# A change to a kernel

A Trainium2 kernel in raw Bass. Each change is traced through the code before it is run; then its result is given, and at the end why.

## The inputs

From the reference program:

~~~python
D_MODEL = 1024
BATCH = 1
SEQ = 256
DEPTH = 2
HEAD_DIM = 64
N_HEADS = D_MODEL // HEAD_DIM
SB_HEADS = N_HEADS // 4
DIL_HEADS = N_HEADS - SB_HEADS
DIL_PATTERNS = ((128, 1), (512, 4), (2048, 16))
DIL_GROUP_HEADS = DIL_HEADS // len(DIL_PATTERNS)
OUT_WIDTH = (SB_HEADS + DIL_GROUP_HEADS) * HEAD_DIM
BLOCK = 128
N_BUCKETS = 32
MAX_DISTANCE = 2048
D_FF = 2816
RWKV_HEAD = 64
RWKV_HEADS = D_MODEL // RWKV_HEAD
D_DECAY_LORA = 64
D_AAA_LORA = 64
D_GATE_LORA = 160
NORM_EPS = 1e-6
GN_EPS = 64e-5
NEG_INF = -1e30
N_EVEN = (DEPTH + 1) // 2
N_ODD = DEPTH // 2
D_PLE = 256
D_POOL = 512
D_CONV = D_MODEL - D_POOL
POOL_WINDOWS = (2, 4, 8, 16)
N_POOL_GROUPS = len(POOL_WINDOWS)
POOL_GROUP_DIM = D_POOL // N_POOL_GROUPS
CONV_WIDTH = 31
D_IN_PROJ = D_POOL + 2 * D_CONV
D_FF_DENSE = 2816
N_EXPERTS = 8
TOP_K = 2
D_FF_EXPERT = 3584
N_DENSE = (DEPTH + 1) // 2
N_MOE = DEPTH // 2
DEEPNORM_ALPHA = (2.0 * DEPTH) ** 0.25
DEEPNORM_BETA = (8.0 * DEPTH) ** -0.25
def setup_inputs(seed=0):
    out = dict(first_inputs(seed))
    for name, value in second_inputs(seed + 1).items():
        if name != "x":
            out[name + "_2"] = value
    return out
def setup_inputs(seed=0):
    import zlib
    import numpy as np
    out = dict(_drawn_inputs(seed))
    spreads = {}
    factors = {'attn_q_norm': 7.901,
     'attn_k_norm': 7.716,
     'rw_w1': 8.0,
     'rw_w2': 8.0,
     'rw_a2': 2.903,
     'rw_kk': 80.579,
     'rw_lnx_b': 8.0,
     'pool_scale_2': 23.347,
     'conv_b_2': 6.582,
     'conv_ln_g_2': 27.573,
     'conv_ln_b_2': 29.994}
    for name, (base, spread) in spreads.items():
        noise = np.random.default_rng([zlib.crc32(name.encode()), seed]).standard_normal(out[name].shape)
        drawn = base * np.exp(spread * noise) if base else spread * noise
        out[name] = __import__('jax').numpy.asarray(drawn.astype(out[name].dtype))
    for name, factor in factors.items():
        out[name] = (out[name] * factor).astype(out[name].dtype)
    return out
~~~

## The kernel

This version passes the check below. Parts that the changes do not touch are left out, as marked.

~~~python
from contextlib import ExitStack
import numpy as np
import concourse.bass as bass
from concourse import mybir
F32 = mybir.dt.float32
F32R = mybir.dt.float32r
ALU = mybir.AluOpType
ACT = mybir.ActivationFunctionType
AX_X = mybir.AxisListType.X
P = 128
D = 1024
T = 256
KT = D // P
# ... lines 14 to 17 left out
CHUNK = 256
UNIT = KT * CHUNK
HEAD = 64
# ... lines 21 to 33 left out
POOL_WINDOWS = (2, 4, 8, 16)
# ... lines 35 to 67 left out
N_LOGIT = P + 2 * P
def constant_arrays():
    row, col = np.arange(P)[:, None], np.arange(P)[None, :]
    c = np.zeros((P, N_CONST), np.float32)
    def put(name, value):
        at = CONST_AT[name]
# ... lines 74 to 86 left out
    before = (row < col).astype(np.float32)
    stick = np.concatenate([before, np.ones((P, P), np.float32), before], axis=1)
# ... lines 89 to 95 left out
    dil = np.concatenate(dil, axis=1)
# ... lines 97 to 101 left out
    rw = np.tile(np.concatenate(rw, axis=1).astype(np.float32), (2, 1))
    t = np.arange(T)
    count = np.stack([1.0 / np.minimum(t + 1.0, w) for w in POOL_WINDOWS]).astype(np.float32)
    count = np.broadcast_to(count.reshape(1, -1), (P, 4 * T))
    pick = np.zeros((N_EXPERTS, N_EXPERTS, P), np.float32)
    pick[np.arange(N_EXPERTS), np.arange(N_EXPERTS), :] = 1.0
    return {"consts": c, "stick_mask": stick, "dilated_mask": dil, "rwkv_masks": rw,
            "moe_tables": np.concatenate([(row < col).astype(np.float32), np.broadcast_to(col, (P, P)).astype(np.float32)],
                                         axis=1),
            "inverse_count": np.ascontiguousarray(count), "expert_rows": pick.reshape(N_EXPERTS, -1)}
# ... lines 112 to 115 left out
def stream_order():
# ... lines 117 to 119 left out
    def ffn(gate, up, down, first, n, before_last=None):
        for i in range(n + 1):
            if i < n:
                order.extend([(gate, first + i, True), (up, first + i, True)])
# ... lines 124 to 127 left out
    n_ffn, n_expert = D_FF // CHUNK, D_FF_EXPERT // CHUNK
# ... lines 129 to 133 left out
    for name, i in (("lora_in", 0), ("rw_wk", 0), ("lora_out", 0), ("gate_in", 0), ("rw_wr", 0), ("rw_wv", 0),
                    ("rw_wk", 1), ("gate_out", 0), ("rw_wr", 1), ("rw_wv", 1)):
# ... lines 136 to 160 left out
class Track:
    def __init__(self, semaphore):
        self.semaphore, self.value, self.count, self.counted = semaphore, {}, 0, False
    def step(self, name):
        self.count += 1
        if self.counted:
            assert self.value[name] == self.count, (name, self.value[name], self.count)
        else:
            assert name not in self.value, name
            self.value[name] = self.count
        return self.semaphore, 1
    def at(self, name):
        return self.semaphore, self.value[name] if self.counted else 1
    def recount(self):
        self.count, self.counted = 0, True
# ... lines 176 to 187 left out
class Kernel:
    def __init__(self, nc, ctx, dram, out):
# ... lines 190 to 212 left out
        at = nc.sbuf_base
        self.xn = sb("normed_T", KT * T)
        other_hi = nc.alloc_sbuf_tensor_at("other_source_hi", [P, KT * T], F32R, offset=at)
        at = nc.sbuf_base
# ... lines 217 to 229 left out
        self.bank = [ctx.enter_context(nc.psum_tensor(f"bank{i}", [P, 512], F32)) for i in range(8)]
        more = [self.arena[:, MORE_RAW_AT + i * UNIT:MORE_RAW_AT + (i + 1) * UNIT] for i in range(MORE_SLOTS)]
        mixes = [self.arena[:, at * UNIT:(at + 1) * UNIT] for _, _, at in AFTER_MIXES.values()]
# ... lines 233 to 235 left out
        self.raw_taken = track("raw_unit_taken")
# ... lines 237 to 251 left out
        self.rw_mm, self.rw_act, self.rw_dve = track("rwkv_lora_done"), track("rwkv_evicted"), track("rwkv_mixed")
# ... lines 253 to 272 left out
        self.unit = {(name, i): n for n, (name, i, _) in enumerate(stream)}
        self.halves = [(n, s) for n, (_, _, split) in enumerate(stream) if split for s in range(2)]
# ... lines 275 to 280 left out
    def place_units(self):
        first = min(n for n, (name, _, _) in enumerate(self.stream) if name.startswith("exp_"))
        self.first_wide = first
        turn = [RAW_SLOTS + i for i in range(MORE_SLOTS)] + [(first - len(AFTER_MIXES) + i) % RAW_SLOTS for i in range(RAW_SLOTS)]
        self.slot, self.landing, self.before = [], [], []
        held = [[] for _ in self.raw_slots]
        placed = 0
        for n, (name, i, _) in enumerate(self.stream):
            if (name, i) in AFTER_MIXES:
                slot = RAW_SLOTS + MORE_SLOTS + list(AFTER_MIXES).index((name, i))
# ... lines 291 to 298 left out
        one = Uncounted()
# ... lines 300 to 309 left out
        at = CONST_AT[name]
# ... lines 311 to 313 left out
    def raw_unit(self, name, i, rows=P, cols=UNIT):
        return self.raw_slots[self.slot[self.unit[name, i]]][0:rows, 0:cols]
    def weights(self, j):
        at = slice((j % HALVES) * HALF, (j % HALVES + 1) * HALF)
# ... lines 318 to 325 left out
def ahead(k, name, i, part, done, most=HALVES):
    n = k.unit[name, i]
    if part is None:
        before = [j for j, (m, _) in enumerate(k.halves) if m < n]
# ... lines 330 to 354 left out
def mm(k, dst, lhsT, rhs, start, stop, shared=False):
    return k.pe.matmul(dst, lhsT, rhs, start=start, stop=stop, skip_group_check=shared)
def mm3(k, dst, w, at, src, src_at, start, stop, shared, moving_weights=False):
    for i, (a, b) in enumerate(((0, 0), (0, 1), (1, 0))):
        lhsT, rhs = (src[b][:, src_at], w[a][:, at]) if moving_weights else (w[a][:, at], src[b][:, src_at])
        ins = mm(k, dst, lhsT, rhs, start and i == 0, stop and i == 2, shared)
# ... lines 361 to 378 left out
        ins = mm(k, k.bank[bank][:, 0:T], k.con("ones"), blk(k.sq, i), i == 0, i == n_k - 1)
# ... lines 380 to 394 left out
        ins = mm(k, k.bank[bank][:, 0:T], k.con("ones"), blk(z, i), i == 0, i == n_k - 1)
# ... lines 396 to 420 left out
def norm_rows(k, f):
    at = ROWS_AT[f]
    return k.arena[:, at:at + D], k.arena[:, at + D:at + 2 * D]
def norm_rows_load(k, f):
    at, (name, layer) = ROWS_AT[f], f
    k.act.dma_start(k.arena[:, at:at + 2 * D], k.dram["norm_rows"][2 * layer + NORMS.index(name)])\
        .then_inc(k.rows_landed[NORMS.index(name)], 16)
# ... lines 428 to 437 left out
def token_norm_vector(k, f, z, centred, ready, by_halves=False):
    n = TokenNorm(k)
    gain, _ = norm_rows(k, f)
# ... lines 441 to 446 left out
    def scale(q):
        tt, c = divmod(q, 2)
# ... lines 449 to 457 left out
    k.dve.wait_ge(k.rows_landed[NORMS.index(f[0])], 16 * (f[1] + 1))
# ... lines 459 to 487 left out
def token_norm_tensor(k, f, centred, banks):
    n = TokenNorm(k)
    for c in range(2):
        for tt in range(TT):
            k.pe.wait_ge(*k.normed.at((f, "centred", 2 * tt + c)))
            k.pe.wait_ge(*k.normed.at((f, "spread", tt)))
            for pair in (2 * c, 2 * c + 1):
                if f[0] == "ln2" and tt == 0 and pair % 2:
                    k.pe.wait_ge(*k.normed.at((f, "centred", 2 + c)))
                for k2 in range(2):
                    at = tt * D + (2 * pair + k2) * P
# ... lines 499 to 513 left out
def norm_to_x_vector(k, f, centred, order=(0, 1, 2, 3)):
    n = TokenNorm(k)
    _, bias = norm_rows(k, f)
    for q in order:
        tt, c = divmod(q, 2)
# ... lines 519 to 534 left out
    for kt, at in tiles:
# ... lines 536 to 538 left out
    for kt, at in tiles:
        ins = mm(k, bank[:, 0:T], w[1][:, at], ffn_source(k, 0, kt), False, kt == KT - 1, True)
# ... lines 541 to 543 left out
def ffn_tensor(k, f, tr, names, first, n, late=False):
    gate_name, up_name, down_name = names
    for i in range(n):
        banks = unit_banks(k, i)
        for part, name in ((0, gate_name), (1, up_name)):
            for s in range(2):
                j = k.half[name, first + i, s]
                k.pe.wait_ge(k.w_hi_ready, j + 1)
                for b in range(2):
# ... lines 553 to 556 left out
                    tiles = [(s * KT // 2 + k4, slice(k4 * CHUNK + b * P, k4 * CHUNK + (b + 1) * P)) for k4 in range(KT // 2)]
# ... lines 558 to 578 left out
def down_tokens_tensor(k, f, tr, name, first, i, n, with_x=False):
    for b in range(2):
# ... lines 581 to 588 left out
        for q in range(4):
            tt, c = divmod(q, 2)
            at = (2 * (i % 2) + b) * T + tt * P
            ins = mm3(k, k.bank[q][:, :], k.weights(j), slice(c * WIDE, (c + 1) * WIDE), k.hidden, slice(at, at + P),
                      i == 0 and b == 0 and not with_x, False, True, True)
        ins.then_inc(k.w_read, 1)
def last_down_tokens_tensor(k, f, tr, name, u, i):
# ... lines 596 to 598 left out
    for q in range(4):
        tt, c = divmod(q, 2)
        for b in range(2):
            at = (2 * (i % 2) + b) * T + tt * P
            ins = mm3(k, k.bank[q][:, :], k.weights(halves[b]), slice(c * WIDE, (c + 1) * WIDE), k.hidden, slice(at, at + P),
                      False, b == 1, True, True)
        ins.then_inc(*tr.down.step((f, q)))
def down_tensor(k, f, tr, name, first, i, n):
    for b in range(2):
# ... lines 608 to 612 left out
        for c in range(KT):
            at = (2 * (i % 2) + b) * T
            ins = mm3(k, k.bank[c // 2][:, (c % 2) * T:(c % 2 + 1) * T], k.weights(j), slice(c * P, (c + 1) * P),
                      k.hidden, slice(at, at + T), i == 0 and b == 0 and c % 2 == 0, i == n - 1 and b == 1, True)
# ... lines 617 to 619 left out
def ffn_scalar(k, f, tr, names, first, n, late=False):
    gate_name, up_name, down_name = names
    def silus(i):
        for b in range(2):
            piece = blk(k.act_buf, 2 * (i % 2) + b)
            k.act.wait_ge(*tr.hidden.at((f, i, b, "gate" if late else "gate_sum")))
            k.act.activation(piece, piece, ACT.Silu).then_inc(*tr.gates.step((f, i, b, "silu")))
    def low(i, b, tile, part):
        bank = unit_banks(k, i)[b][part]
        k.act.copy(blk(tile, 2 * (i % 2) + b), bank[:, T:2 * T]).then_inc(*tr.gates.step((f, i, b, ("gate", "up")[part])))
    for i in range(n):
# ... lines 631 to 642 left out
        if first_late:
            root_scalar(k, f, 7, D, "eps_rms")
# ... lines 645 to 658 left out
def ffn_vector(k, f, tr, names, first, n, late=False):
# ... lines 660 to 664 left out
    def total(i, b, tile, part, name):
        piece = blk(tile, 2 * (i % 2) + b)
        k.dve.wait_ge(*tr.gates.at((f, i, b, ("gate", "up")[part])))
        k.dve.tensor_tensor(piece, piece, unit_banks(k, i)[b][part][:, 0:T], ALU.add)\
            .then_inc(*tr.hidden.step((f, i, b, name)))
    for i in range(n):
# ... lines 671 to 674 left out
        if late and i > 0:
            for b in range(2):
                rooted(i, b, k.act_buf, "gate_sum", "gate")
# ... lines 678 to 680 left out
        if late and i == 0:
            root_vector(k, f)
            for b in range(2):
                rooted(i, b, k.act_buf, "gate_sum", "gate")
# ... lines 685 to 719 left out
FFN_UNITS = D_FF // CHUNK
EXPERT_UNITS = D_FF_EXPERT // CHUNK
# ... lines 722 to 748 left out
        if residual is not None and i in (0, KT // 2):
# ... lines 750 to 769 left out
def project_tensor(k, name, i, bank, fill=None, tokens_first=False, between=None, blocks=1):
    for s in range(2):
        jh = k.half[name, i, s]
        k.pe.wait_ge(k.w_ready, jh + 1)
        for j in range(2):
            for k4 in range(KT // 2):
# ... lines 776 to 778 left out
                at, src_at = slice(k4 * CHUNK + j * P, k4 * CHUNK + (j + 1) * P), slice(kt * T, (kt + 1) * T)
                if tokens_first:
                    at = slice(k4 * CHUNK, (k4 + 1) * CHUNK)
                    src_at = slice(kt * T + j * P, kt * T + (j + 1) * P)
# ... lines 783 to 791 left out
        at = 3 * A
# ... lines 793 to 824 left out
def attention_tensor(k):
    a = AttentionTiles(k)
    for i in range(12):
# ... lines 828 to 840 left out
        for u in NORM_AFTER.get(i, ()):
# ... lines 842 to 869 left out
def attention_out_tensor(k, u, s, blocks):
# ... lines 871 to 873 left out
    at = slice((MERGED_AT + 2 * u + s) * T, (MERGED_AT + 2 * u + s + 1) * T)
    for c in blocks:
        ins = mm3(k, k.bank[OUT_BANKS[c // 2]][:, (c % 2) * T:(c % 2 + 1) * T], k.weights(j), slice(c * P, (c + 1) * P),
# ... lines 877 to 882 left out
    bank = k.bank[SUMS_BANK]
# ... lines 884 to 886 left out
        ins = mm(k, bank[:, T + tt:T + tt + 1], k.sq[:, tt * P:(tt + 1) * P], k.con("ones")[:, 0:1], True, True)
    ins.then_inc(*k.norm_sums.step(("attn", "square")))
def stick_scores_tensor(k, a, h):
    rows, block, bank = slice(HEAD * (h % 2), HEAD * (h % 2) + HEAD), h // 2, k.bank[h]
# ... lines 891 to 893 left out
    mm(k, bank[:, 0:T], a.K[rows, block * T:block * T + P], a.Q[rows, block * T:(block + 1) * T], True, False, True)
    mm(k, bank[:, T:N_LOGIT], a.K[rows, block * T + P:(block + 1) * T], a.Q[rows, block * T + P:(block + 1) * T],
       False, False, True).then_inc(*k.at_mm.step(("stick", h)))
def stick_sums_tensor(k, a, h):
    bank, plus, between = k.bank[h], a.slot[h][:, N_LOGIT:2 * N_LOGIT], a.slot[h][:, 2 * N_LOGIT:3 * N_LOGIT]
# ... lines 899 to 904 left out
def stick_values_tensor(k, a, h):
    rows, bank, wt = slice(HEAD * (h % 2), HEAD * (h % 2) + HEAD), k.bank[h], a.slot[h][:, 3 * N_LOGIT:4 * N_LOGIT]
    k.pe.wait_ge(*k.at_act.at(("unit", 2)))
    k.pe.wait_ge(*k.at_dve.at(("weights", h)))
    mm(k, bank[rows, 0:T], a.V[:, h * HEAD:(h + 1) * HEAD], wt[:, 0:T], True, False, True)
    mm(k, bank[rows, P:T], a.V[:, D + h * HEAD:D + (h + 1) * HEAD], wt[:, T:N_LOGIT], False, True, True)\
        .then_inc(*k.at_mm.step(("stick_values", h)))
def dilated_logits_tensor(k, a, j):
    rows = slice(HEAD * (j % 2), HEAD * (j % 2) + HEAD)
# ... lines 914 to 916 left out
    for tt in (1, 0):
# ... lines 918 to 921 left out
        for g in range(N_GROUPS):
            block = 2 + (GROUP_HEADS * g + j) // 2
            a0 = (g % per_bank) * n_keys
            ins = mm(k, task_banks(k, j, tt)[g // per_bank][:, a0:a0 + n_keys],
                     a.Q[rows, block * T + tt * P:block * T + (tt + 1) * P], a.K[rows, block * T:block * T + n_keys],
# ... lines 927 to 937 left out
def dilated_values_tensor(k, a, j):
    rows = slice(HEAD * (j % 2), HEAD * (j % 2) + HEAD)
    for tt in (1, 0):
        n, pt = N_GROUPS * (tt + 1), a.task(j, tt)[:, N_GROUPS * T:2 * N_GROUPS * T]
        k.pe.wait_ge(*k.at_act.at(("turned", j, tt, (n - 1) // 4)))
        for p in range(n):
            g, s_tile = p // (tt + 1), p % (tt + 1)
            head = SB_HEADS + GROUP_HEADS * g + j
            ins = mm(k, task_banks(k, j, tt)[0][rows, 0:P],
                     a.V[:, s_tile * D + head * HEAD:s_tile * D + (head + 1) * HEAD], pt[:, p * P:(p + 1) * P],
# ... lines 948 to 952 left out
def attention_scalar(k):
# ... lines 954 to 960 left out
    for i in range(12):
# ... lines 962 to 970 left out
        if i == 1:
            root_scalar(k, "attn", SUMS_BANK, D, "eps_rms")
            k.act.activation(a.std_of_token, k.bank[SUMS_BANK][:, T:T + TT], ACT.Sqrt, bias=k.con("eps_rms"), scale=1.0 / D)\
                .then_inc(*k.norm_roots.step(("attn", "std_of_token")))
        bank = k.bank[unit_bank(i)]
        if i in BY_TOKENS:
# ... lines 977 to 980 left out
            for tt in range(TT):
                ins = k.act.activation(a.V[:, tt * D + block * T:tt * D + (block + 1) * T], bank[:, tt * T:(tt + 1) * T],
# ... lines 983 to 1004 left out
        for u in NORM_AFTER.get(i, ()):
# ... lines 1006 to 1010 left out
        if i == 5:
            for h in range(SB_HEADS):
                rows = slice(HEAD * (h % 2), HEAD * (h % 2) + HEAD)
                k.act.wait_ge(*k.at_mm.at(("stick_values", h)))
                k.act.copy(a.merged[rows, h // 2 * T:(h // 2 + 1) * T], k.bank[h][rows, 0:T])\
# ... lines 1016 to 1019 left out
    for j in range(GROUP_HEADS):
# ... lines 1021 to 1023 left out
        rows = slice(HEAD * (j % 2), HEAD * (j % 2) + HEAD)
        for tt in (1, 0):
            at = (2 + j // 2) * T + tt * P
            k.act.wait_ge(*k.at_mm.at(("values", j, tt)))
            k.act.copy(a.merged[rows, at:at + P], task_banks(k, j, tt)[0][rows, 0:P])\
# ... lines 1029 to 1049 left out
def attention_vector(k):
# ... lines 1051 to 1058 left out
    for i in range(12):
# ... lines 1060 to 1092 left out
        for u in NORM_AFTER.get(i, ()):
# ... lines 1094 to 1156 left out
        ins = k.pool.tensor_tensor(piece, piece, masked, ALU.add)
# ... lines 1158 to 1165 left out
class RwkvTiles:
    def __init__(self, k):
# ... lines 1168 to 1174 left out
        at = 9 * A
        self.lora = k.arena[:, at:at + 4 * T]
# ... lines 1177 to 1185 left out
        self.v = [k.act_buf[:, 2 * i * T:2 * (i + 1) * T] for i in range(2)]
        self.homes = [(w[:, 0:A], w[:, A:2 * A]) for w in (k.w_hi_scratch[:, :], k.w_lo_scratch[:, :])]
        self.ar = k.arena[:, 0:2 * A].rearrange("p (w x) -> p w x", w=2)
MIX_R, MIX_W, MIX_K, MIX_V, MIX_A, MIX_G = range(6)
PAIRS = 2
UNITS = KT // PAIRS
ROUNDS = 26
RW_USES = [("lora", 0), ("K", 0)] + [("out", i) for i in range(8)] + [("gate_in", 0), ("norm", 0), ("R", 0),
                                                                                ("V", 0), ("inv", 0)]
for _u in range(1, UNITS):
    RW_USES += [("K", _u), ("bonus", _u - 1), ("turn", _u - 1)] + [("gate", _c) for _c in range(4) if _u == 1]
    RW_USES += [("R", _u), ("norm", _u), ("inv", _u), ("V", _u)]
RW_USES += [("bonus", UNITS - 1), ("turn", UNITS - 1)] + [("wo", _u) for _u in range(4)]
# ... lines 1199 to 1204 stand in the diff
    n = RW_USES.index(use)
    if n >= 4:
        earlier = RW_USES[n - 4]
        if earlier[0] == "inv":
            k.pe.wait_ge(*k.rw_pre_dve.at(("unit", earlier[1])))
        elif earlier[0] == "bonus":
            k.pe.wait_ge(*k.rw_pre_dve.at(earlier))
        else:
            k.pe.wait_ge(*k.rw_act.at(earlier))
    return use_bank(k, use)
def unit_of(tile, u):
    return tile[:, 2 * u * T:(2 * u + 2) * T]
def steps(program, n):
    for _ in range(n):
        next(program)
        yield
def rwkv_project_tensor(k, t, use, name, u, which):
    w = k.raw_unit(name, u)
    k.pe.wait_ge(*k.landed(k.unit[name, u]))
    bank = claim_bank(k, (use, u))
    for j in range(2):
        for kt in range(KT):
            if j == 0 and u == 0:
                k.pe.wait_ge(*k.rw_dve.at((which, kt)))
            ins = mm(k, bank[:, j * T:(j + 1) * T], w[:, kt * CHUNK + j * P:kt * CHUNK + (j + 1) * P],
                     blk(t.xm[which], kt), kt == 0, kt == KT - 1)
            if j == 1 and kt == KT - 1:
                ins.then_inc(*k.raw_taken.step((name, u)))
            yield
def key_norm_tensor(k, t, u):
    k.pe.wait_ge(*k.rw_pre_act.at(("squares", u)))
    bank = claim_bank(k, ("norm", u))
    for i in range(2 * TT):
        ins = mm(k, bank[:, 2 * i:2 * i + 2], t.kk2[:, i * P:(i + 1) * P], k.con("head_ones")[:, 0:P:HEAD], True, True)
    ins.then_inc(*k.rw_mm.step(("norm", u)))
def key_inverse_tensor(k, t, u):
    k.pe.wait_ge(*k.rw_pre_dve.at(("inverse", u)))
    bank = claim_bank(k, ("inv", u))
    for i in range(2 * TT):
        ins = mm(k, bank[:, i * P:(i + 1) * P], t.tmp[:, i * P:(i + 1) * P], k.con("ident"), True, True)
    ins.then_inc(*k.rw_mm.step(("inv", u)))
def bonus_tensor(k, t, u):
    k.pe.wait_ge(*k.rw_pre_dve.at(("rk", u)))
    bank = claim_bank(k, ("bonus", u))
    for j in range(2):
        ins = mm(k, bank[:, j * T:(j + 1) * T], k.con("head_ones"), blk(t.tmp, j), True, True)
    ins.then_inc(*k.rw_mm.step(("bonus", u)))
def turn_values_tensor(k, t, u):
    bank = claim_bank(k, ("turn", u))
    k.pe.wait_ge(*k.rw_act.at(("V", u)))
    for j in range(2):
        for s in range(TT):
            ins = k.pe.transpose(bank[:, (2 * j + s) * P:(2 * j + s + 1) * P],
                                 blk(t.v[u % 2], j)[:, s * P:(s + 1) * P], k.con("ident"))
    ins.then_inc(*k.rw_mm.step(("turn", u)))
def gate_out_tensor(k, t):
# ... lines 1261 to 1275 stand in the diff
        k.pe.wait_ge(*k.landed(k.unit["rw_wo", u]))
        claim_bank(k, ("wo", u))
    for kt in blocks:
        k.pe.wait_ge(*k.pair_fin[kt % PAIRS].at((kt, "out")))
        for j in range(2):
            ins = mm(k, use_bank(k, ("wo", u))[:, j * T:(j + 1) * T], w[:, kt * CHUNK + j * P:kt * CHUNK + (j + 1) * P],
                     blk(t.r, kt), kt == 0 and j == 0, kt == KT - 1, True)
            if kt == KT - 1 and j == 1:
                ins.then_inc(*k.raw_taken.step(("rw_wo", u)))
            yield
def dense_tensor(k, t, p):
    u = p + 1
# ... lines 1288 to 1309 left out
def rwkv_tensor(k):
# ... lines 1311 to 1313 left out
    w_in, w_out = k.raw_unit("lora_in", 0), k.raw_unit("lora_out", 0, P, D)
    bank = use_bank(k, ("lora", 0))
# ... lines 1316 to 1319 left out
        ins = mm(k, bank[:, 1:T], w_in[:, (KT + kt) * P:(KT + kt + 1) * P], blk(k.xn, kt)[:, 0:T - 1], False, kt == KT - 1)
    ins.then_inc(*k.raw_taken.step(("lora_in", 0)))
    for _ in rwkv_project_tensor(k, t, "K", "rw_wk", 0, MIX_K):
        pass
    k.pe.wait_ge(*k.landed(k.unit["lora_out", 0]))
    k.pe.wait_ge(*k.rw_act.at(("lora", 0)))
    for c in range(0, KT, 2):
        banks = [claim_bank(k, ("out", c + i)) for i in range(2)]
        for j in range(2):
            for i in range(2):
                ins = mm(k, banks[i][:, j * T:(j + 1) * T], w_out[part(i), (c + j) * P:(c + j + 1) * P],
                         t.lora[part(i), 0:T], True, True)
                if j == 1:
                    ins.then_inc(*(k.raw_taken.step(("lora_out", 0)) if c + i == 7 else k.rw_mm.step(("out", c + i))))
    for _ in rwkv_project_tensor(k, t, "gate_in", "gate_in", 0, MIX_G):
        pass
    key_norm_tensor(k, t, 0)
    for _ in rwkv_project_tensor(k, t, "R", "rw_wr", 0, MIX_R):
        pass
    values = rwkv_project_tensor(k, t, "V", "rw_wv", 0, MIX_V)
    for _ in steps(values, KT):
        pass
    key_inverse_tensor(k, t, 0)
    for _ in values:
        pass
    for p in range(UNITS):
        pairs = [pair_tensor(k, t, PAIRS * p + i, i) for i in range(PAIRS)]
        dense = dense_tensor(k, t, p)
# ... lines 1348 to 1354 stand in the diff
            for _ in wo_tensor(k, t, v, blocks):
                pass
def values_scalar(k, t, u):
    if u >= 2:
        k.act.wait_ge(*k.rw_pre_dve.at(("bonus", u - 2)))
    k.act.wait_ge(*k.raw_taken.at(("rw_wv", u)))
    k.act.copy(t.v[u % 2], use_bank(k, ("V", u))[:, :]).then_inc(*k.rw_act.step(("V", u)))
def turned_scalar(k, t, u):
    k.act.wait_ge(*k.rw_mm.at(("turn", u)))
    k.act.copy(unit_of(t.VN, u), use_bank(k, ("turn", u))[:, :]).then_inc(*k.rw_act.step(("turn", u)))
def keys_scalar(k, t, u):
    k.act.wait_ge(*k.raw_taken.at(("rw_wk", u)))
    k.act.copy(unit_of(t.kx, u), use_bank(k, ("K", u))[:, :]).then_inc(*k.rw_act.step(("K", u)))
# ... lines 1368 to 1370 left out
def key_root_scalar(k, t, u):
    k.act.wait_ge(*k.rw_mm.at(("norm", u)))
    k.act.activation(t.root, use_bank(k, ("norm", u))[:, 0:8], ACT.Sqrt).then_inc(*k.rw_act.step(("norm", u)))
def rate_scalar(k, t, u):
    k.act.wait_ge(*k.raw_taken.at(("rw_wr", u)))
    k.act.copy(unit_of(t.r, u), use_bank(k, ("R", u))[:, :]).then_inc(*k.rw_act.step(("R", u)))
def gate_scalar(k, t, c):
    k.act.wait_ge(*(k.raw_taken.at(("gate_out", 0)) if c == 3 else k.rw_mm.at(("gate", c))))
    k.act.copy(unit_of(t.g, c), use_bank(k, ("gate", c))[:, :]).then_inc(*k.rw_act.step(("gate", c)))
# ... lines 1380 to 1382 left out
    at = 64 + which * KT + kt
# ... lines 1384 to 1386 left out
def rwkv_scalar(k):
    t = RwkvTiles(k)
    squares_scalar(k, "rwkv", k.x, KT, lambda i: k.act.wait_ge(*k.x_added.at(("half2", i))))
    root_scalar(k, "rwkv", 4, D, "eps_rms")
# ... lines 1391 to 1399 left out
    k.act.wait_ge(*k.raw_taken.at(("lora_in", 0)))
    for i, func in enumerate((ACT.Tanh, ACT.Copy)):
        ins = k.act.activation(t.lora[part(i), 0:T], use_bank(k, ("lora", 0))[part(i), 0:T], func)
    ins.then_inc(*k.rw_act.step(("lora", 0)))
# ... lines 1404 to 1407 left out
    for c in range(0, KT, 2):
        for i, (dst, offset) in enumerate(((t.ld, "rw_w0"), (t.a, "rw_a0"))):
            n = c + i
            k.act.wait_ge(*(k.raw_taken.at(("lora_out", 0)) if n == 7 else k.rw_mm.at(("out", n))))
            for j in range(2):
                ins = k.act.activation(blk(dst, c + j), use_bank(k, ("out", n))[:, j * T:(j + 1) * T], ACT.Sigmoid,
# ... lines 1414 to 1417 left out
    k.act.wait_ge(*k.raw_taken.at(("gate_in", 0)))
    k.act.activation(t.lora[:, 2 * T:4 * T], use_bank(k, ("gate_in", 0))[:, :], ACT.Sigmoid)\
        .then_inc(*k.rw_act.step(("gate_in", 0)))
# ... lines 1421 to 1428 left out
    for p in range(UNITS):
        u = p + 1
        pairs = [pair_scalar(k, t, PAIRS * p + i, i) for i in range(PAIRS)]
        for n in range(ROUNDS):
            for pair in pairs:
                next(pair, None)
            if n == 0:
                values_scalar(k, t, p)
            elif n == 2:
                turned_scalar(k, t, p)
            elif n == 8 and u < UNITS:
                keys_scalar(k, t, u)
            elif n == 10 and u < UNITS:
                squares_of_keys_scalar(k, t, u)
            elif n == 14 and u < UNITS:
# ... lines 1444 to 1451 stand in the diff
def key_unit_vector(k, t, u):
    dve, ve = k.dve, k.rw_pre_dve
    dve.wait_ge(*k.rw_act.at(("K", u)))
    for j in range(2):
        ins = dve.tensor_scalar(blk(t.kk, j), blk(t.kx, 2 * u + j), k.col("rw_kk", 2 * u + j), None, ALU.mult)
    ins.then_inc(*ve.step(("kk", u)))
def key_rate_vector(k, t, u):
    dve, ve = k.dve, k.rw_pre_dve
    for j in range(2):
        ins = dve.tensor_scalar(blk(t.tmp, j), blk(t.a, 2 * u + j), -1.0, k.col("rw_ka", 2 * u + j), ALU.add, ALU.mult)
    ins.then_inc(*ve.step(("ka", u)))
    dve.wait_ge(*ve.at(("ka", u)))
# ... lines 1464 to 1473 left out
def key_scaled_vector(k, t, u):
    dve, ve = k.dve, k.rw_pre_dve
    dve.wait_ge(*k.rw_mm.at(("inv", u)))
    dve.tensor_tensor(t.kk, t.kk, use_bank(k, ("inv", u))[:, :], ALU.mult).then_inc(*ve.step(("unit", u)))
# ... lines 1478 to 1494 left out
        ins = dve.scalar_tensor_tensor(blk(t.tmp, j), blk(t.r, c), k.col("rw_rk", c), blk(t.kx, c), ALU.mult, ALU.mult)
# ... lines 1496 to 1502 left out
def bonus_vector(k, t, u):
    k.dve.wait_ge(*k.rw_mm.at(("bonus", u)))
    k.dve.wait_ge(*k.rw_act.at(("V", u)))
    k.dve.tensor_tensor(unit_of(t.bonus, u), use_bank(k, ("bonus", u))[:, :], t.v[u % 2], ALU.mult)\
# ... lines 1507 to 1509 left out
def rwkv_vector(k):
# ... lines 1511 to 1541 left out
    for step in (key_inverse_vector, key_scaled_vector, decayed_vector, rate_key_vector, rate_grown_vector, key_shrunk_vector):
# ... lines 1543 to 1555 left out
    for v in range(4):
        dve.wait_ge(*k.raw_taken.at(("rw_wo", v)))
        for j in range(2):
            c = 2 * v + j
            dve.tensor_tensor(blk(k.x, c), blk(k.x, c), use_bank(k, ("wo", v))[:, j * T:(j + 1) * T], ALU.add)\
                .then_inc(*k.x_added.step(("rwkv", c)))
def lora_weights_gpsimd(k):
    at = PARAM_AT["rw_mix"]
# ... lines 1564 to 1600 left out
def part(i):
    return slice(i * HEAD, (i + 1) * HEAD)
# ... lines 1603 to 1609 left out
        at = 4 * N_MAT * C
# ... lines 1611 to 1616 left out
        self.S = [t.states[:, (slot * 4 + i) * HEAD:(slot * 4 + i + 1) * HEAD] for i in range(4)]
# ... lines 1618 to 1624 left out
def chunk_columns(s, c):
    return slice(s * P + c * C, s * P + (c + 1) * C)
# ... lines 1627 to 1630 left out
def pair_tensor(k, t, kt, slot):
# ... lines 1632 to 1696 left out
    for n in range(4):
        s, c = divmod(n, 2)
# ... lines 1699 to 1741 left out
def pair_scalar(k, t, kt, slot):
# ... lines 1743 to 1758 left out
    for n in range(4):
        s, c = divmod(n, 2)
# ... lines 1761 to 1779 left out
def pair_vector(k, t, kt, slot):
# ... lines 1781 to 1795 left out
        for to, at, mask in ((z.Ti, 0, 8), (z.TiT, P, 2)):
# ... lines 1797 to 1802 left out
    earlier = finish_vector(k, t, kt - PAIRS, slot) if kt >= PAIRS else None
# ... lines 1804 to 1819 left out
    for n in range(4):
        s, c = divmod(n, 2)
# ... lines 1822 to 1841 left out
        ins = dve.tensor_tensor(piece, z.b[c][:, 0:P].rearrange("p (s t) -> p s t", s=TT), piece, ALU.add)
# ... lines 1843 to 1849 left out
def finish_vector(k, t, kt, slot):
# ... lines 1851 to 1864 left out
    dve.wait_ge(*k.rw_act.at(("gate", 3)))
# ... lines 1866 to 1890 left out
    at = ARENA - 4 * TE_TAPS * P
# ... lines 1892 to 1895 left out
        ins = k.pool.tensor_scalar(tap_matrix(k, i), k.con("ident"), k.col("conv_w_2", (layer * CONV_WIDTH + j) * 4 + g),
                                   None, ALU.mult)
    ins.then_inc(*k.mix_pool.step((layer, "taps")))
class MixerTiles:
    def __init__(self, k):
        at = 0
        for name, n in (("up", 4 * UP), ("s_a", 4 * UP), ("s_b", 4 * UP), ("vp", 4 * VP), ("val", 4 * T), ("y", 4 * T),
                        ("cat", KT * T), ("inv", 4 * T), ("dd", 4 * T), ("z", KT * T), ("gate", 4 * T)):
# ... lines 1904 to 1927 left out
            else:
                self.gate = tile
        self.sums = {0: self.s_a, 1: self.s_b, 2: self.s_a, 3: self.s_b}
def mixer_tensor(k, layer):
# ... lines 1932 to 1940 left out
    for g in range(4):
        ins = mm(k, k.bank[g][:, 0:T], w[:, g * P:(g + 1) * P], t.dd[:, g, :], True, True)
        ins.then_inc(*(k.mix_mm.step((layer, "pool", g)) if g < 3 else k.raw_taken.step(("pool_w_2", layer))))
# ... lines 1944 to 1964 left out
    for half in range(2):
        j = k.half["conv_pw_2", layer, half]
        k.pe.wait_ge(k.w_ready, j + 1)
        for c in range(4):
            for k2 in range(2):
# ... lines 1970 to 1973 left out
                ins = mm3(k, k.bank[6 + c // 2][:, (c % 2) * T:(c % 2 + 1) * T], k.weights(j), slice(at, at + P),
                          k.source, slice((4 + kt) * T, (5 + kt) * T), kt == 0 and c % 2 == 0, kt == 3, True)
# ... lines 1976 to 1983 left out
    for q in range(4):
        tt, c = divmod(q, 2)
        for s in range(2):
            at = (6 + s) * T + tt * P
            ins = mm3(k, k.bank[q][:, :], k.weights(halves[s]), slice(c * WIDE, (c + 1) * WIDE), k.source, slice(at, at + P),
# ... lines 1989 to 1992 left out
def mixer_out_tensor(k, layer, v, s, fill):
# ... lines 1994 to 1996 left out
    for q in range(4):
        tt, c = divmod(q, 2)
        at = kt * T + tt * P
        ins = mm3(k, k.bank[q][:, :], k.weights(j), slice(c * WIDE, (c + 1) * WIDE), k.source, slice(at, at + P),
                  kt == 0, False, True, True)
    ins.then_inc(k.w_read, 1)
def mixer_scalar(k, layer):
# ... lines 2004 to 2011 left out
    for q, u in enumerate(IN_ORDER):
        split_both(split_hi, k, "w_in_2", 6 * layer + u)
        bank, two = k.bank[4 + q % 4], slice(2 * (u % 2) * T, 2 * (u % 2) * T + 2 * T)
# ... lines 2015 to 2020 left out
        else:
            ins = k.act.activation(t.gate[:, two], bank[:, :], ACT.Sigmoid)
        ins.then_inc(*k.mix_act.step((layer, "in", q)))
    split_hi(k, "pool_w_2", layer)
    for g in range(4):
        k.act.wait_ge(*(k.mix_mm.at((layer, "pool", g)) if g < 3 else k.raw_taken.at(("pool_w_2", layer))))
# ... lines 2027 to 2077 left out
def some(steps, n):
    for _ in range(n):
        next(steps, None)
def mixer_vector(k, layer):
# ... lines 2082 to 2086 left out
    for q, u in enumerate(IN_ORDER):
# ... lines 2088 to 2091 left out
        if u >= 4:
            k.dve.wait_ge(*k.mix_act.at((layer, "in", q)))
            for g in (2 * (u - 4), 2 * (u - 4) + 1):
                k.dve.tensor_tensor(t.vp[:, g, PAD_CONV:VP], blk(t.val, g), blk(t.gate, g), ALU.mult)\
# ... lines 2096 to 2166 left out
        ins = k.pool.tensor_tensor(t.dd[:, i, :], t.sums[i][:, i, PAD_POOL:UP], t.inv[:, i, :], ALU.mult)
# ... lines 2168 to 2180 left out
def per_layer_input_tensor(k, layer, s, taken):
# ... lines 2182 to 2184 left out
    for q in range(4):
        tt, c = divmod(q, 2)
        at = s * T + tt * P
        ins = mm3(k, k.bank[PLE_BANKS[layer][q]][:, :], k.weights(j), slice(c * WIDE, (c + 1) * WIDE), k.p_parts,
                  slice(at, at + P), s == 0, s == 1, True, True)
    if taken:
        ins.then_inc(k.w_read, taken)
def gate_products_tensor(k, layer, u, s, tt):
    c, j, ins = u // 2, k.half["ple_gate_w_2", 4 * layer + u, s], None
    for k2 in range(2):
        kt = 4 * (u % 2) + 2 * s + k2
        at = kt * T + tt * P
        ins = mm3(k, k.bank[GATE_BANKS[layer][2 * tt + c]][:, :], k.weights(j), slice(k2 * WIDE, (k2 + 1) * WIDE), k.source,
                  slice(at, at + P), kt == 0, kt == KT - 1, True, True)
    return ins
def per_layer_tensor(k, layer):
# ... lines 2201 to 2217 left out
    if layer == 0:
        banks = gate_turn_banks(0)
        for pair in range(KT // 2):
            for tt in range(TT):
                k.pe.wait_ge(*k.x_added.at((("ple", 0), 2 * tt + pair // 2)))
            for k2 in range(2):
                for tt in range(TT):
                    at = tt * D + (2 * pair + k2) * P
# ... lines 2226 to 2231 left out
def per_layer_scalar(k, layer):
    gate, _ = per_layer_tiles(k)
# ... lines 2234 to 2240 left out
    for u in range(4):
# ... lines 2242 to 2245 left out
        if u % 2:
            for tt in range(TT):
                q = 2 * tt + u // 2
                k.act.wait_ge(*(k.ple_mm.at(layer) if u == 3 and tt == 0 else k.taken("ple_gate_w_2", 4 * layer + u)))
                k.act.activation(quarter(gate, q), k.bank[GATE_BANKS[layer][q]][:, :], ACT.Sigmoid)\
# ... lines 2251 to 2255 left out
def per_layer_vector(k, layer):
    gate, prod = per_layer_tiles(k)
# ... lines 2258 to 2262 left out
        at = lambda q: 2 * (q % 2) + q // 2
# ... lines 2264 to 2268 left out
    for u in range(4):
# ... lines 2270 to 2275 left out
        if u % 2:
            for tt in range(TT):
                q = 2 * tt + u // 2
                k.dve.wait_ge(*k.ple_act.at((layer, q)))
                k.dve.tensor_tensor(quarter(prod, q), quarter(gate, q), k.bank[PLE_BANKS[layer][q]][:, :], ALU.mult)\
# ... lines 2281 to 2289 left out
class MoeTiles:
    def __init__(self, k):
# ... lines 2292 to 2294 left out
        self.columns = [small[:, 4 * TT * E + i * TT:4 * TT * E + (i + 1) * TT] for i in range(6)]
# ... lines 2296 to 2298 left out
        self.earlier, self.ramp = k.arena[:, 4352:4352 + P], k.arena[:, 4352 + P:4352 + 2 * P]
        self.rows = k.arena[0:E, 0:E * P]
# ... lines 2301 to 2305 left out
        self.y_own = [[y[:, i * D:(i + 1) * D] for y in (k.y_hi, k.y_lo)] for i in range(2)]
# ... lines 2307 to 2312 left out
def moe_tables_load(k):
    t = MoeTiles(k)
    k.act.dma_start(k.arena[:, 4352:4352 + 2 * P], k.dram["moe_tables"]).then_inc(k.moe_landed, 16)
    k.act.dma_start(t.rows, k.dram["expert_rows"]).then_inc(k.moe_landed, 16)
def route_tensor(k):
    t = MoeTiles(k)
    at = PARAM_AT["router_w_2"]
# ... lines 2320 to 2326 left out
    ones, bank = k.con("ones"), k.bank[4]
# ... lines 2328 to 2394 left out
def either(k, engine, begin, all_way, own_way, begin_inside=False):
    before, steps_before = (k.hi_done, k.lo_done), k.own_mm.count
# ... lines 2397 to 2410 left out
    after = k.hi_done, k.lo_done
    k.hi_done, k.lo_done = before
    if begin_inside:
        k.own_mm.count = steps_before
# ... lines 2415 to 2419 left out
def all_products_tensor(k, i):
    tr = k.all
    banks = [k.bank[4 + 2 * (i % 2)], k.bank[5 + 2 * (i % 2)]]
    for q in range(4):
        j = k.half[EXPERT_IN, 2 * i + q // 2, q % 2]
        k.pe.wait_ge(k.w_ready, j + 1)
        for b in range(2):
            if q == 0 and i >= 2:
                k.pe.wait_ge(*tr.hidden.at(("all", i - 2, b, "bank")))
            for k2 in range(2):
# ... lines 2430 to 2432 left out
                for part in range(2):
                    at = k2 * 2 * CHUNK + part * CHUNK + b * P
                    ins = mm3(k, banks[b][:, part * T:(part + 1) * T], k.weights(j), slice(at, at + P), k.source,
                              slice(kt * T, (kt + 1) * T), kt == 0 and part == 0, kt == KT - 1, True)
# ... lines 2437 to 2439 left out
def all_tensor(k):
# ... lines 2441 to 2443 left out
        ins = k.pe.transpose(k.bank[6][0:E, tt * P:(tt + 1) * P], t.gates[:, tt * E:(tt + 1) * E], k.con("ident"))
    ins.then_inc(*k.spread_mm.step("turned"))
    k.pe.wait_ge(*k.spread_act.at("turned"))
    for e in range(0, E, 2):
        if e >= 4:
            k.pe.wait_ge(*k.spread_act.at(e - 4))
        for j in range(2):
            ins = mm(k, k.bank[4 + e // 2 % 2][:, j * T:(j + 1) * T], t.rows[:, (e + j) * P:(e + j + 1) * P], t.gT, True, True)
# ... lines 2452 to 2464 left out
def moe_z_tensor(k, u, stop):
    c, tt = divmod(u, 2)
# ... lines 2467 to 2553 left out
def own_gather_tensor(k, t, p, banks):
# ... lines 2555 to 2561 left out
    for i in range(4):
        for low in range(2):
# ... lines 2564 to 2569 left out
            for k2 in range(2):
                for tt in range(TT):
                    at = tt * D + (2 * i + k2) * P
# ... lines 2573 to 2579 left out
        bank, at = banks.next(sc.at(("back", e))), e % 2 * P
# ... lines 2581 to 2597 left out
        bank = k.bank[6 + spare % 2]
# ... lines 2599 to 2601 left out
def own_pick_vector(k, t, p):
# ... lines 2603 to 2607 left out
    for tt in range(TT):
        for e in (2 * p, 2 * p + 1):
            at, c = tt * T + e % 2 * P, slice(tt * E + e, tt * E + e + 1)
# ... lines 2611 to 2620 left out
def own_tensor(k):
# ... lines 2622 to 2626 left out
    def products(n, part):
        e, i = divmod(n, EXPERT_UNITS)
        bank = k.bank[4 + n % 2]
        for s in range(2):
# ... lines 2631 to 2635 left out
            for k2 in range(2):
                kt = 4 * part + 2 * s + k2
                at = kt * T + e % 2 * P
                ins = mm3(k, bank[:, :], k.weights(j), slice(k2 * 2 * CHUNK, (k2 + 1) * 2 * CHUNK),
                          t.tokens[e // 2 % 2], slice(at, at + P), kt == 0, kt == KT - 1, False, True)
# ... lines 2641 to 2643 left out
        bank = spare_bank(ve.at(("hidden", n)))
# ... lines 2645 to 2647 left out
    def down(n):
        e, i = divmod(n, EXPERT_UNITS)
        y0 = 2 * (e % 2)
        for s in range(2):
# ... lines 2652 to 2656 left out
            for c in range(2):
                at = n % 2 * T + s * P
                ins = mm3(k, k.bank[y0 + c][:, :], k.weights(j), slice(c * 512, (c + 1) * 512), k.hidden,
                          slice(at, at + P), i == 0 and s == 0, i == EXPERT_UNITS - 1 and s == 1, True, True)
            ins.then_inc(k.w_read, 1)
    def last_down():
# ... lines 2663 to 2665 left out
        for c in range(2):
            for s in range(2):
                at = last % 2 * T + s * P
                ins = mm3(k, k.bank[2 * ((E - 1) % 2) + c][:, :], k.weights(halves[s]), slice(c * 512, (c + 1) * 512),
                          k.hidden, slice(at, at + P), False, s == 1, True, True)
            ins.then_inc(*mt.step(f"y{c}"))
    def last_scatter():
        e, before = E - 1, SCATTER_AFTER[E - 1] - 1
# ... lines 2674 to 2687 left out
    def scatter(g, u):
        bank, group = spare_bank(ve.at(("z", g, u))), SCATTERED[g]
        for e in group:
            c, tt = divmod(u, 2)
# ... lines 2692 to 2699 left out
    for n in range(last + 1):
        e, i = divmod(n, EXPERT_UNITS)
# ... lines 2702 to 2718 left out
def own_scalar(k):
# ... lines 2720 to 2729 left out
    def down(n):
        e, i = divmod(n, EXPERT_UNITS)
# ... lines 2732 to 2746 left out
    for n in range(last + 1):
        e, i = divmod(n, EXPERT_UNITS)
# ... lines 2749 to 2766 left out
def own_vector(k):
# ... lines 2768 to 2776 left out
    def y_low(e, c):
        q, at = e % 2, slice(c * 512, (c + 1) * 512)
# ... lines 2779 to 2782 left out
    def scatter(g, u, spare):
        spare += 1
        c, tt = divmod(u, 2)
# ... lines 2786 to 2791 left out
    for n in range(last + 1):
        e, i = divmod(n, EXPERT_UNITS)
# ... lines 2794 to 2833 left out
def scalar_program(k):
# ... lines 2835 to 2855 left out
    for q in (0, 2, 1, 3):
        tt, c = divmod(q, 2)
# ... lines 2858 to 2890 left out
def sync_program(k):
    for n, (name, i, _) in enumerate(k.stream):
        if (name, i) in AFTER_MIXES:
            k.sp.wait_ge(*k.raw_taken.at(AFTER_MIXES[name, i][0:2]))
        elif k.before[n] is not None:
# ... lines 2896 to 2898 left out
            else:
                k.sp.wait_ge(*k.raw_taken.at((before_name, before_i)))
# ... lines 2901 to 2905 left out
        rows, cols = src.shape
# ... lines 2907 to 2910 left out
        k.sp.dma_start(k.raw_slots[k.slot[n]][0:rows, 0:cols], src).then_inc(k.slot_landed[k.slot[n]], 16)
# ... lines 2912 to 2921 left out
def column_units(w):
    w = np.asarray(w)
    w = w.reshape(-1, KT, P, w.shape[-1] // CHUNK, CHUNK)
    return np.ascontiguousarray(w.transpose(0, 3, 2, 1, 4)).reshape(-1, P, UNIT)
def side_by_side(a, b):
    w = np.stack([column_units(a), column_units(b)], axis=1).reshape(-1, 2, P, KT, CHUNK)
    return np.ascontiguousarray(w.reshape(-1, 2, P, 2, KT // 2, CHUNK).transpose(0, 3, 2, 4, 1, 5)).reshape(-1, P, UNIT)
def row_units(w):
    w = np.asarray(w).reshape(-1, 2, P, D)
    return np.ascontiguousarray(w.transpose(0, 2, 1, 3)).reshape(-1, P, UNIT)
def token_T(a):
    f = a.shape[-1]
    return np.ascontiguousarray(a.reshape(T, f // P, P).transpose(2, 1, 0)).reshape(P, f // P * T)
def lay_out(inp):
    d = dict(constant_arrays())
    d["x"] = token_T(inp["x"].reshape(T, D))
    d["p_2"] = np.stack([token_T(inp["p_2"][i].reshape(T, -1)) for i in range(2)])
    cols = []
    for name, n in PARAMS:
        a = np.asarray(inp[name])
        if name in ("attn_q_norm", "attn_k_norm"):
            c = np.concatenate([a.reshape(HEAD, 1)] * 2, axis=0)
# ... lines 2944 to 2948 left out
    d["params"] = np.ascontiguousarray(np.concatenate(cols, axis=1))
    for name in ("ffn_w_gate", "ffn_w_up", "attn_w_in", "rw_wr", "rw_wk", "rw_wv", "rw_wo", "w_in_2",
                 "dense_w1_2", "dense_w3_2"):
        d[name] = column_units(inp[name])
    d["exp_in_2"] = side_by_side(inp["exp_w1_2"], inp["exp_w3_2"])
    for name in ("ffn_w_down", "attn_w_out", "dense_w2_2", "exp_w2_2", "ple_w_2", "w_out_2"):
        d[name] = row_units(inp[name])
    gate = np.asarray(inp["ple_gate_w_2"]).reshape(2, 2, 4, P, 2, 512)
    d["ple_gate_w_2"] = np.ascontiguousarray(gate.transpose(0, 4, 1, 3, 2, 5)).reshape(-1, P, UNIT)
    rows = [np.concatenate([inp[name + "_g_2"][layer], inp[name + "_b_2"][layer]])
            for layer in range(2) for name in NORMS]
    d["norm_rows"] = np.ascontiguousarray(np.broadcast_to(np.stack(rows)[:, None, :], (4, P, 2 * D)))
    k_blocks = lambda w: np.asarray(w).reshape(KT, P, -1).transpose(1, 0, 2)
    lora_in = np.concatenate([k_blocks(inp["rw_w1"]), k_blocks(inp["rw_a1"])], axis=2).reshape(P, -1)
# ... lines 2963 to 2971 stand in the diff
    bucket = bucket_of_distance()
    table = np.asarray(inp["rel_bias"])
    rows = []
    for j in range(GROUP_HEADS):
        for tile in range(TT):
            dist = tile * P + np.arange(P)[:, None] - np.arange(P * (tile + 1))[None, :]
            at = bucket[np.maximum(dist, 0)]
            for g in range(N_GROUPS):
                rows.append(table[:, GROUP_HEADS * g + j][at])
    d["rel_bias"] = np.concatenate(rows, axis=1)
    return {k: np.ascontiguousarray(v) for k, v in d.items()}
def kernel(**inputs):
    import concourse.bacc as bacc
# ... lines 2985 to 2987 left out
    dram = {name: nc.dram_tensor(f"in_{name}", a.shape, mybir.dt.from_np(a.dtype), kind="ExternalInput").ap()
            for name, a in arrays.items()}
    out = nc.dram_tensor("out", (T, D), F32, kind="ExternalOutput").ap()
    kernel_body(nc, dram, out)
    result = run_bass_kernel_spmd(nc, [{f"in_{name}": a for name, a in arrays.items()}], core_ids=[0])
    return result.results[0]["out"].reshape(1, T, D)
~~~

## The check

Each version is built for the chip and then run in the instruction-level simulator with its race detector on. The run must end, and the outputs must be finite and agree with the reference within bounds. A version can fail by a data race, a semaphore race, a deadlock, NaN or inf, wrong values, a read of memory that it has not written, or a refusal by the build. The simulator fills memory that was never written with NaN and refuses most reads of bytes that still belong to an earlier tile. The race detector takes semaphore waits and drains, with what follows from them, as order. Queue order serves between TensorE's matmuls and transposes, except in the row-tile case below; on another engine it does not order a compute instruction's write after an earlier compute instruction's read, whatever the distance. It also counts as data races, when nothing orders them, two engines on one PSUM bank and 32-partition quadrant, reads included; two matmuls from different row tiles of one tiling mode into one bank and quadrant; and two Pool instructions in which different Q7 cores both read or both write the same 16 partitions, the cores being counted from each operand's start partition. A wait on an engine's compute instruction covers its earlier compute instructions. Most reads of SBUF or PSUM bytes last written under another tensor's name are refused, padding included.

## Change 1, to the kernel above

~~~diff
--- before.py
+++ after.py
@@ -1199,6 +1199,8 @@
 DENSE_STEPS = [4, 5] + [3, 0] * 5 + [2] * 10 + [3, 3, 2]
 LAST_STEPS = [2, 2] + [3, 0] * 5 + [1] * 10 + [2, 2, 1]
 GATE_ROUNDS = (8, 10, 12, 14)
+GATE_STEPS = (3, 2, 3, 2)
+GATE_REST = 32
 def use_bank(k, use):
     return k.bank[4 + RW_USES.index(use) % 4]
 def claim_bank(k, use):
@@ -1261,15 +1263,21 @@
     w = k.raw_unit("gate_out", 0)
     k.pe.wait_ge(*k.landed(k.unit["gate_out", 0]))
     k.pe.wait_ge(*k.rw_act.at(("gate_in", 0)))
-    for c in range(0, KT, 2):
-        bank = claim_bank(k, ("gate", c // 2))
-        for j in range(2):
-            for i in range(2):
-                ins = mm(k, bank[:, j * T:(j + 1) * T], w[:, i * D + (c + j) * P:i * D + (c + j + 1) * P],
-                         t.lora[:, (2 + i) * T:(3 + i) * T], i == 0, i == 1)
-                if i == 1 and j == 1:
-                    ins.then_inc(*(k.raw_taken.step(("gate_out", 0)) if c == KT - 2 else k.rw_mm.step(("gate", c // 2))))
-                yield
+    for c in range(0, KT, 4):
+        for q in range(4):
+            g, j = (c + q) // 2, q % 2
+            if j == 0:
+                claim_bank(k, ("gate", g))
+            mm(k, use_bank(k, ("gate", g))[:, j * T:(j + 1) * T], w[:, (c + q) * P:(c + q + 1) * P],
+               t.lora[:, 2 * T:3 * T], j == 0, False, True)
+            yield
+        for q in range(4):
+            g, j, rows = (c + q) // 2, q % 2, slice(q * GATE_REST, (q + 1) * GATE_REST)
+            ins = mm(k, use_bank(k, ("gate", g))[:, j * T:(j + 1) * T], w[rows, D + (c + q) * P:D + (c + q + 1) * P],
+                     t.lora[rows, 3 * T:4 * T], False, True, True)
+            if j == 1:
+                ins.then_inc(*(k.raw_taken.step(("gate_out", 0)) if c + q == KT - 1 else k.rw_mm.step(("gate", g))))
+        yield
 def wo_tensor(k, t, u, blocks):
     w = k.raw_unit("rw_wo", u)
     if 0 in blocks:
@@ -1348,7 +1356,7 @@
         for n, count in enumerate(DENSE_STEPS if p < UNITS - 1 else LAST_STEPS):
             for pair in pairs:
                 next(pair)
-            for _ in range(count + (4 if p == 0 and n in GATE_ROUNDS else 0)):
+            for _ in range(count + (GATE_STEPS[GATE_ROUNDS.index(n)] if p == 0 and n in GATE_ROUNDS else 0)):
                 next(dense, None)
     for blocks in (range(KT - 2 * PAIRS, KT - PAIRS), range(KT - PAIRS, KT)):
         for v in range(4):
@@ -1444,8 +1452,9 @@
                 key_root_scalar(k, t, u)
             elif n == 18 and u < UNITS:
                 rate_scalar(k, t, u)
-            if p == 0 and n - 1 in GATE_ROUNDS:
-                gate_scalar(k, t, GATE_ROUNDS.index(n - 1))
+            if p == 0 and n - 1 in GATE_ROUNDS[1::2]:
+                for c in range(2):
+                    gate_scalar(k, t, GATE_ROUNDS.index(n - 1) - 1 + c)
     for i in range(PAIRS):
         k.act.wait_ge(*k.pair_fin[i].at((KT - PAIRS + i, "out")))
     split_hi(k, "rw_wo", 3)
@@ -2963,9 +2972,9 @@
     d["lora_in"] = np.concatenate([lora_in, lora_in], axis=1)[None]
     d["lora_out"] = np.concatenate([inp["rw_w2"][0], inp["rw_a2"][0]], axis=0)[None]
     g1 = np.asarray(inp["rw_g1"][0])
-    d["gate_in"] = column_units(np.pad(g1, ((0, 0), (0, CHUNK - g1.shape[1]))))
+    d["gate_in"] = column_units(np.concatenate([g1[:, 0:P]] + [g1[:, P:P + GATE_REST]] * (P // GATE_REST), axis=1))
     g2 = np.asarray(inp["rw_g2"][0])
-    d["gate_out"] = row_units(np.pad(g2, ((0, CHUNK - g2.shape[0]), (0, 0))))
+    d["gate_out"] = row_units(np.concatenate([g2[0:P]] + [g2[P:P + GATE_REST]] * (P // GATE_REST), axis=0))
     d["pool_w_2"] = np.ascontiguousarray(np.asarray(inp["pool_w_2"]).transpose(0, 2, 1, 3)).reshape(2, P, 4 * P)
     d["conv_pw_2"] = np.ascontiguousarray(
         np.asarray(inp["conv_pw_2"]).reshape(2, 4, P, 512).transpose(0, 2, 1, 3)).reshape(2, P, UNIT)
~~~

### Trace

1. The hunks, in the diff's order.
- Constants: `GATE_STEPS = (3, 2, 3, 2)` and `GATE_REST = 32` are added.
- `gate_out_tensor`: the loop over `c` goes by 4. Four 128-row matmuls are followed by four 32-row matmuls. It touches the `("gate", g)` banks, `w`, `t.lora`, `rw_mm` and `raw_taken`.
- `rwkv_tensor`: the number of extra dense steps per gate round becomes 3, 2, 3, 2 instead of 4 each.
- `rwkv_scalar`: the gate copies move to rounds 11 and 15, two in each.
- `lay_out`: `gate_in` and `gate_out` carry the last 32 of 160 lora rows four times in place of zero padding.

2. Layout. `g1` is 1024 by 160. `[g1[:, 0:P]] + [g1[:, P:P + GATE_REST]] * 4` gives 128 + 4*32 = 256 columns, which is `CHUNK`, so `column_units` keeps its shape. `g2` becomes 256 rows, which `row_units` reshapes to one unit of two 128-row blocks, with block 1 at columns D to 2D.
The `gate_in` projection puts block j in bank columns j*T. `k.act.activation(t.lora[:, 2 * T:4 * T], use_bank(k, ("gate_in", 0))[:, :], ACT.Sigmoid)` writes all 128 partitions of both blocks. So `t.lora[rows, 3T:4T]` at rows 0, 32, 64 and 96 holds the same 32 lora values four times, all written. The weights `w[rows, D + ...]` are the same 32 rows four times. One 32-row product per output block is therefore the right remainder; the arithmetic is sound and no byte is unwritten.

3. Banks. In `RW_USES`, positions 0 to 14 run from `("lora", 0)` to `("inv", 0)`. Then K1 is 15, bonus0 16, turn0 17, gates 0 to 3 are 18 to 21, and R1 is 22. `use_bank` gives 4 + n % 4, so gates 0 to 3 are banks 6, 7, 4 and 5.
The claims wait as follows: gate 0 on inv 0 (`rw_pre_dve` unit 0), gate 1 on `rw_act` K1, gate 2 on `rw_pre_dve` bonus 0, gate 3 on `rw_act` turn 0. Each bank is claimed at j == 0, before its first write. The claims are complete.

4. Accumulation flags, c = 0.
- q=0: bank 6 columns 0:256, start=True.
- q=1: bank 6 columns 256:512, start=False.
- q=2 and q=3: the same in bank 7.

Does q=1 with start=False add stale data? The Trainium skill's PSUM page says the first matmul's flag clears the written-bits of the whole 2 KiB bank in the quadrants it writes, here all four. So q=1 meets clear bits and overwrites, and the later 32-row matmuls add. Values are right if the order holds.

5. The 32-row matmuls, c = 0. The code is `rows = slice(q * GATE_REST, (q + 1) * GATE_REST)` with destination `use_bank(k, ("gate", g))[:, j * T:(j + 1) * T]`.
- q=0: rows 0:32, row tile 0, bank 6 columns 0:256.
- q=1: rows 32:64, row tile 32, bank 6 columns 256:512.
- q=2: rows 64:96, row tile 64, bank 7 columns 0:256.
- q=3: rows 96:128, row tile 96, bank 7 columns 256:512.

Start partitions 0, 32, 64 and 96 are legal tile positions, and each moving operand starts on the same partition as its weights. No build rule is broken here.

6. Does anything order q=0 against q=1? Both write all 128 partitions of bank 6, so all four quadrants are shared, though the columns differ. Both are 32-row, 128-column tiles, so one tiling mode, with different row tiles.
The PSUM page states that different row tiles may not access one PSUM bank at the same time, that software must synchronise them, and that disjoint columns do not help, since the collision is per bank and quadrant. Queue order, by the check's own rule, does not serve across row tiles.
Between the two instructions the loop body holds no `wait_ge`, no drain and no yield: the `yield` comes after the loop over q. The only increment is on j == 1, after the fact. So the pair is unordered.
The same holds for q=2 with q=3 in bank 7, and at c = 4 for banks 4 and 5. All four pairs are exposed.

7. Contrast with `lora_out`, to test whether the reading of row tiles is right. There `w_out[part(i), ...]` uses 64-row tiles 0 and 64, but the destination is `banks[i]`, two separate claimed banks; `part(0)` always writes `banks[0]` and `part(1)` always `banks[1]`. Adjacent row tiles never meet in one bank there. The changed loop numbers its row tiles by q but its banks by q // 2, so it does meet.

8. The 128-row matmul just before each 32-row one is of another tiling mode, so the same-mode rule does not name it; the 128-row products and the remainder on the same columns stay in queue order.

9. Semaphore steps. Increments fall at q=1 and q=3: for c = 0, `rw_mm` gate 0 and gate 1; for c = 4, `rw_mm` gate 2, and `raw_taken` gate_out at c + q == 7. `gate_scalar` waits on the same names. Could the increment at q=1 fail to cover q=0? The check counts a wait on an engine's compute instruction as covering its earlier compute instructions, so the copy is ordered after both; the fault lies between the writes alone.

10. Step counts. One c makes four yields plus one, five in all; rounds 8 and 10 give 3 + 2, rounds 12 and 14 give 3 + 2, ten in total. The third step, in round 8, claims gate 1 and waits for `("K", 1)`, which `keys_scalar` supplies at scalar round 8, after the pair steps of that round. The tensor pair steps of round 8 are already issued when the claim blocks, so the printed lines show no cycle. The body of `dense_tensor` is left out, so its exact interleaving stays open.
Gates 0 and 1 are copied at scalar round 11, gates 2 and 3 at round 15. The norm of unit 1 needs gate 1, copied before `key_root_scalar` of round 14. `inv` and `V` of unit 1 need gates 2 and 3, which round 15 provides without any later wait in front of them in the printed text. `finish_vector` waits on `("gate", 3)`, still the last gate stepped. No deadlock is visible.

11. Weighing. Layout, flags, claims and counts hold. The certain fault on every schedule is step 6: back-to-back matmuls from row tiles 0 and 32 into bank 6, all quadrants, with nothing between them. The values would be right by arithmetic, so the race detector is what should stop the version. The forecast is a data race of the PSUM bank kind; the remaining doubt is a hang through the unseen dense interleaving.

Verdict before the run: it fails with a data race (chance of passing: 5 in 100).

### Result

The version failed with a data race.

~~~text
PsumBankConflict: PSUM bank conflict (core 0): PE WRITE(bank6) and the earlier PE WRITE(bank6) both use PSUM bank 6, partitions 0-31, and nothing orders them: the earlier instruction is PE instruction #4895 and engine PE is only synchronized with PE instructions through #4890. PSUM collision: two Tensor Engine matmuls from different row tiles (stationary operands at SBUF partitions 0 and 32, tiling mode 32x128) write the same PSUM bank quadrant (partitions 0-127 and 0-127) without ordering. The PE array runs different row tiles of one tiling mode concurrently; on trn2 this is NRT error 1004 (PSUM_COLLISION) at 4 or more fp32 columns per matmul and silently wrong sums at 1-2 columns.
Prior Instruction I-5850 :  PE Matmult out=[dt.float32@bank6_set:[[512, 128], [1, 256]]] in=[dt.float32@arena_set+19200:[[23296, 32], [1, 256]], dt.float32@raw_weights_set+1024:[[6144, 32], [1, 128]]] start_tensor_calc=False stop_tensor_calc=True tile_size=(32, 128) tile_position=(0, 0) 
Current Instruction I-5851 :  PE Matmult out=[dt.float32@bank6_set+256:[[512, 128], [1, 256]]] in=[dt.float32@arena_set+764672:[[23296, 32], [1, 256]], dt.float32@raw_weights_set+197760:[[6144, 32], [1, 128]]] start_tensor_calc=False stop_tensor_calc=True tile_size=(32, 128) tile_position=(32, 0)  update:S[rwkv_lora_done]++1
~~~

## Trying a fix

Step 6 found this fault. The message's prior I-5850 and current I-5851 are q=0 and q=1 at c = 0: tile positions (0, 0) and (32, 0), both writing `bank6`. The repair must make `rows` follow the bank number `g`, not `q`, in all four banks.

~~~diff
--- before.py
+++ after.py
@@ -1272,6 +1272,7 @@
                t.lora[:, 2 * T:3 * T], j == 0, False, True)
             yield
-        for q in range(4):
-            g, j, rows = (c + q) // 2, q % 2, slice(q * GATE_REST, (q + 1) * GATE_REST)
+        for q in (0, 2, 1, 3):
+            g, j = (c + q) // 2, q % 2
+            rows = slice(g * GATE_REST, (g + 1) * GATE_REST)
             ins = mm(k, use_bank(k, ("gate", g))[:, j * T:(j + 1) * T], w[rows, D + (c + q) * P:D + (c + q + 1) * P],
                      t.lora[rows, 3 * T:4 * T], False, True, True)
~~~

Both remainders of a bank now use one row tile: gates 0 to 3 take tiles 0, 32, 64 and 96, so queue order serves inside each bank. Neighbouring matmuls still use different row tiles, now in different banks. All four weight copies stay in use, and increments keep their order, gate 0, 1, 2, then `raw_taken`. Yields are unchanged. The remaining risk is the left-out dense interleaving, where a claim could wait for the later gate copies. Chance of passing: 78 in 100.

The patched version passed the check.

The run confirms that one row tile per bank ends the conflict and that the left-out dense interleaving does not hang; it was not run on a chip. The patch cures the fault with no added wait. It gives up some of the spread: each group of four remainders uses two row tiles, not four. "The repair must make `rows` follow the bank number `g`" is too strong, since a wait between the tiles would also order them.

## Why change 1 failed

The rule that decides the case stands in the check, the message and the Trainium skill's PSUM page: different row tiles of one tiling mode may not write one bank and quadrant at the same time, and queue order does not serve there. Before the change both halves of the product used 128-row operands, hence a single row tile. The fault is real on the chip: the page measured error 1004 at four or more fp32 columns, and these matmuls have 256.

The trace in hindsight. The forecast was right. Step 6 decided it; step 7 rightly contrasted `lora_out`, where each row part has its own bank.

Step 8's picture of the order is false: within `gate_out_tensor`, "The 128-row matmul just before each 32-row one" holds only for q = 0 of each group of four; the other three follow a 32-row matmul. Its conclusion stands: the message names a pair of one tiling mode, and the patched version still puts 32-row matmuls after 128-row ones into the same banks, and no wait printed in `gate_out_tensor` is for those 128-row products.

Step 10's claim timing in round 8 rests on the left-out body of `dense_tensor`. The patched version keeps the claims, the yields and the copy rounds and ran to the end, which answers the hang doubt of steps 10 and 11, and its outputs bear out the layout of step 2 and the flags of step 4. The failing run stopped at the first pair, so the other three exposed pairs were not seen as collisions, and its values were not compared.

To carry over. When a matmul is split into small row tiles to run side by side, list row tile and bank for each instruction: two different row tiles of one tiling mode writing the same bank and quadrant need a wait or a drain that orders them, even in disjoint columns.
